# A change to a kernel

A Trainium2 kernel in Tile. Each change is traced through the code before it is run; then its result is given, and at the end why.

## The inputs

From the reference program:

~~~python
D_MODEL = 1024
BATCH = 1
SEQ = 1024
DEPTH = 2
CHUNK = 64
N_LEFT_CHUNKS = 8
BAND = (N_LEFT_CHUNKS + 1) * CHUNK
HEAD_DIM = 64
N_HEADS_A = 8
N_HEADS_B = 8
A_W = N_HEADS_A * HEAD_DIM
B_W = N_HEADS_B * HEAD_DIM
MIX_W = A_W + B_W
REL_CLIP = 256
Q_BLOCK = 128
LRU_WIDTH = D_MODEL
LRU_BLOCKS = 4
LRU_BLOCK_W = LRU_WIDTH // LRU_BLOCKS
CONV_WIDTH = 4
LRU_C = 8.0
D_FF = -(-(8 * D_MODEL) // (3 * 256)) * 256
RMS_EPS = 1e-6
N_ATTN_LAYERS = (DEPTH + 1) // 2
N_REC_LAYERS = DEPTH // 2
kernel_name = "hybrid_chunked_sb_rglru_trunk"
_drawn_inputs = setup_inputs
def setup_inputs(seed: int = 0) -> dict:
    key = jax.random.key(seed)
    ks = jax.random.split(key, 24)
    f32 = jnp.float32
    def nrm(k, shape, fan_in):
        return jax.random.normal(k, shape, f32) * (fan_in ** -0.5)
    def gain(k, shape):
        return 1.0 + 0.05 * jax.random.normal(k, shape, f32)
    u = jax.random.uniform(ks[12], (N_REC_LAYERS, LRU_WIDTH), f32, 0.9, 0.999)
    base = u ** (1.0 / LRU_C)
    lam = jnp.log(base) - jnp.log1p(-base)
    return {
        'x': jax.random.normal(ks[0], (BATCH, SEQ, D_MODEL), f32),
        'attn_w_in': nrm(ks[1], (N_ATTN_LAYERS, D_MODEL, 3 * MIX_W), D_MODEL),
        'attn_rel_bias': 0.2 * jax.random.normal(ks[2], (N_ATTN_LAYERS, N_HEADS_A, 2 * REL_CLIP + 1), f32),
        'attn_w_out': nrm(ks[3], (N_ATTN_LAYERS, MIX_W, D_MODEL), MIX_W),
        'rg_w_in': nrm(ks[4], (N_REC_LAYERS, D_MODEL, 2 * LRU_WIDTH), D_MODEL),
        'rg_conv_w': nrm(ks[5], (N_REC_LAYERS, CONV_WIDTH, 1, LRU_WIDTH), CONV_WIDTH),
        'rg_conv_b': 0.01 * jax.random.normal(ks[6], (N_REC_LAYERS, LRU_WIDTH), f32),
        'rg_w_a': nrm(ks[7], (N_REC_LAYERS, LRU_BLOCKS, LRU_BLOCK_W, LRU_BLOCK_W), LRU_BLOCK_W),
        'rg_b_a': 0.01 * jax.random.normal(ks[8], (N_REC_LAYERS, LRU_BLOCKS, LRU_BLOCK_W), f32),
        'rg_w_i': nrm(ks[9], (N_REC_LAYERS, LRU_BLOCKS, LRU_BLOCK_W, LRU_BLOCK_W), LRU_BLOCK_W),
        'rg_b_i': 0.01 * jax.random.normal(ks[10], (N_REC_LAYERS, LRU_BLOCKS, LRU_BLOCK_W), f32),
        'rg_lambda': lam,
        'rg_w_out': nrm(ks[11], (N_REC_LAYERS, LRU_WIDTH, D_MODEL), LRU_WIDTH),
        'norm_mix_pre': gain(ks[13], (DEPTH, D_MODEL)),
        'norm_mix_post': gain(ks[14], (DEPTH, D_MODEL)),
        'norm_ffn_pre': gain(ks[15], (DEPTH, D_MODEL)),
        'norm_ffn_post': gain(ks[16], (DEPTH, D_MODEL)),
        'ffn_w_gate': nrm(ks[17], (DEPTH, D_MODEL, D_FF), D_MODEL),
        'ffn_w_up': nrm(ks[18], (DEPTH, D_MODEL, D_FF), D_MODEL),
        'ffn_w_down': nrm(ks[19], (DEPTH, D_FF, D_MODEL), D_FF),
    }
def setup_inputs(seed=0):
    import zlib
    import numpy as np
    out = dict(_drawn_inputs(seed))
    spreads = {}
    factors = {'rg_b_a': 50.485, 'rg_b_i': 28.122}
    for name, (base, spread) in spreads.items():
        noise = np.random.default_rng([zlib.crc32(name.encode()), seed]).standard_normal(out[name].shape)
        drawn = base * np.exp(spread * noise) if base else spread * noise
        out[name] = __import__('jax').numpy.asarray(drawn.astype(out[name].dtype))
    for name, factor in factors.items():
        out[name] = (out[name] * factor).astype(out[name].dtype)
    return out
~~~

## The kernel

This version passes the check below. Parts that the changes do not touch are left out, as marked.

~~~python
from contextlib import ExitStack, contextmanager, nullcontext
import concourse.bass as bass
import concourse.tile as tile
from concourse import mybir
from concourse.masks import make_identity
from concourse._compat import with_exitstack
F32 = mybir.dt.float32
F32R = mybir.dt.float32r
BF16 = mybir.dt.bfloat16
AF = mybir.ActivationFunctionType
ALU = mybir.AluOpType
PSUM = bass.MemoryType.PSUM
P = 128
S = 1024
D = 1024
KT = D // P
HALF = 512
NT = S // P
FF = 2816
NF = FF // P
EPS = 1e-6
BIG = 1e30
class HiddenT:
    def __init__(self, trunk, pool):
        self.nc = trunk.nc
        self.half = [tuple(pool.tile([P, KT, HALF], F32R, tag="hT", bufs=4, name=trunk.uid("hT"))
                           for _ in range(2)) for _ in range(2)]
    def take(self, t, pst, scratch, pool):
        nc = self.nc
        tok = slice((t % 4) * P, (t % 4) * P + P)
        hh, hl = (h[:, :, tok] for h in self.half[t // 4])
        for q, ps in enumerate(pst):
            hi = hh[:, 4 * q:4 * q + 4]
            self.last = nc.scalar.copy(hi, ps).ins
            nc.vector.tensor_tensor(hl[:, 4 * q:4 * q + 4], ps, hi.bitcast(F32), op=ALU.subtract)
class HiddenS:
    GROUPS = ((0, 2), (2, 1), (3, 4))
    def __init__(self, trunk, pool):
        self.nc, self.uid = trunk.nc, trunk.uid
        self.g = [[pool.tile([P, n, 4, 512], F32R, tag=f"b{i}{z}", name=trunk.uid("hS"))
                   for z in range(2)] for i, (_, n) in enumerate(self.GROUPS)]
        self.f = {}
    def op(self, i, z, kt):
        for (i0, n), g in zip(self.GROUPS, self.g):
            if i0 <= i < i0 + n:
                return g[z][:, i - i0, kt, :]
    def take(self, t, ps, scratch, pool):
        nc = self.nc
        cols = slice((t % 4) * P, (t % 4) * P + P)
        def new(tag, bufs):
            return pool.tile([P, 2, 4, P], F32, tag=tag, bufs=bufs, name=self.uid(tag))
        def cast(o, x):
            self.last = nc.scalar.copy(o, x).ins
        def sub(o, x, y):
            nc.vector.tensor_tensor(o, x, y, op=ALU.subtract)
        def split(h, l, src):
            cast(h, src)
            sub(l, src, h.bitcast(F32))
        b0, b1, b2 = self.g
        if t < 4:
            f = self.f[t] = new("f", 2)
            for q in range(2):
                split(b0[0][:, q, :, cols], b0[1][:, q, :, cols], ps[q])
                cast(f[:, q], ps[q])
            return
        b12, b22 = ps
        f, e = self.f[t - 4], new("e", 1)
        cast(e[:, 1], b12)
        sub(f[:, 0], b12, f[:, 0])
        split(b1[0][:, 0, :, cols], b1[1][:, 0, :, cols], b22)
        sub(e[:, 1], b22, e[:, 1])
        sub(e[:, 0], b22, f[:, 0])
        sub(f[:, 1], f[:, 1], e[:, 0])
        for src, i in ((e, slice(1, 3)), (f, slice(0, 4, 3))):
            split(b2[0][:, i, :, cols], b2[1][:, i, :, cols], src)
class Trunk:
    def __init__(self, ctx, tc, io):
        self.ctx, self.tc, self.nc, self.io = ctx, tc, tc.nc, io
        nc = self.nc
        self.const = ctx.enter_context(tc.tile_pool(name="const", bufs=1))
        self.main = ctx.enter_context(tc.tile_pool(name="main", bufs=1))
        self.dram = ctx.enter_context(
            tc.tile_pool(name="dram", bufs=1, space=bass.MemoryType.DRAM))
        c = self.const
        self.ident = c.tile([P, P], F32, name="ident")
        make_identity(nc, self.ident)
        self.neghalf = c.tile([P, 1], F32, name="neghalf")
        nc.vector.memset(self.neghalf, -0.5)
        self.zero = c.tile([P, 1], F32, name="zero")
        nc.vector.memset(self.zero, 0.0)
        self.gcol = c.tile([P, 3, KT], F32, name="gcol")
# ... lines 92 to 94 left out
    def pool(self, name, side="left"):
        with self.tc.tile_pool(name=name, bufs=1, side=side, reuse_waits="tile") as p:
            yield p
    def uid(self, s):
        self.n += 1
        return f"{s}{self.n}"
    def split(self, src, a, b, gain=None):
        nc, m = self.nc, self.main
        raw = m.tile([P, 1024], F32, tag="raw", bufs=3, name=self.uid("raw"))
        nc.sync.dma_start(raw.rearrange("p (a b) -> p a b", a=a), src)
        if gain is not None:
            v = raw.rearrange("p (a b) -> p a b", a=a)
            nc.vector.tensor_tensor(v, v, gain.rearrange("p (a o) -> p a o", o=1).to_broadcast([P, a, b]),
                                    op=ALU.mult)
        hi = m.tile([P, 1024], F32R, tag="w", bufs=8, name=self.uid("whi"))
        lo = m.tile([P, 1024], F32R, tag="w", bufs=8, name=self.uid("wlo"))
        nc.scalar.copy(hi, raw)
        nc.vector.tensor_tensor(lo, raw, hi.bitcast(F32), op=ALU.subtract)
        return (hi.rearrange("p (a b) -> p a b", a=a),
                lo.rearrange("p (a b) -> p a b", a=a))
    def proj_T(self, ps, w, cols, hT, half):
        nc = self.nc
        wh, wl = w
        hh, hl = hT.half[half]
        for kt in range(KT):
            nc.tensor.matmul(ps, wh[:, kt, cols], hh[:, kt, :], start=kt == 0, stop=False)
            nc.tensor.matmul(ps, wh[:, kt, cols], hl[:, kt, :], start=False, stop=False)
            nc.tensor.matmul(ps, wl[:, kt, cols], hh[:, kt, :], start=False, stop=kt == KT - 1)
    def rstd(self, pool, parts, junk):
        nc = self.nc
        rs = pool.tile([P, 1], F32, tag="rs", bufs=4, name=self.uid("rs"))
        ss = [pool.tile([P, 1], F32, tag="ss", bufs=4, name=self.uid("ss")) for _ in parts]
        for p, o in zip(parts, ss):
            nc.scalar.activation(junk, p, AF.Square, accum_out=o)
        if len(parts) == 2:
            nc.gpsimd.tensor_tensor(ss[0], ss[0], ss[1], op=ALU.add)
        nc.gpsimd.tensor_scalar(rs, ss[0], 1.0 / D, EPS, op0=ALU.mult, op1=ALU.add)
        nc.gpsimd.tensor_tensor(rs, rs, self.neghalf, op=ALU.pow)
        return rs
    def gain(self, pool, tag, vec, bufs=1):
        g = pool.tile([P, D], F32, tag=tag, bufs=bufs, name=self.uid("g"))
        self.load(g, vec.rearrange("(o d) -> o d", o=1).to_broadcast([P, D]))
        return g
    def load(self, dst, src):
        if self.mark is None:
            return self.nc.sync.dma_start(dst, src)
        with self.tc.issue_after(self.mark):
            return self.nc.sync.dma_start(dst, src)
    def pre_norm(self, pool, x, h, g, sink, t, psum):
        nc = self.nc
        rs = self.rstd(pool, [x], h)
        if g is None:
            nc.scalar.activation(h, x, AF.Copy, scale=rs)
        else:
            nc.vector.scalar_tensor_tensor(h, x, rs, g, op0=ALU.mult, op1=ALU.mult)
        pst = []
        for q in range(2):
            ps = psum()
            for j in range(4):
                kt = 4 * q + j
                nc.tensor.transpose(ps[:, j * P:(j + 1) * P], h[:, kt * P:(kt + 1) * P], self.ident)
            pst.append(ps.rearrange("p (a b) -> p a b", a=4))
        sink.take(t, pst, h, pool)
    def post_norm(self, ms, mg, x_src, x_dst, t, gpost, sink, pool, g=None):
        nc = self.nc
        x = pool.tile([P, D], F32, tag="nx", bufs=2, name=self.uid("x"))
        self.load(x, x_src[t * P:(t + 1) * P, :])
        junk = pool.tile([P, D // len(ms)], BF16, tag="junk", bufs=1, name=self.uid("junk"))
        if mg is ms[0][1]:
            rs = self.rstd(pool, [m for _, m in ms], junk)
        for c, m in ms:
            nc.vector.tensor_tensor(mg[:, c], m, gpost[:, c], op=ALU.mult)
        if mg is not ms[0][1]:
            rs = self.rstd(pool, [m for _, m in ms], junk)
        nc.vector.scalar_tensor_tensor(x, mg, rs, x, op0=ALU.mult, op1=ALU.add)
        nc.sync.dma_start(x_dst[t * P:(t + 1) * P, :], x)
        if sink is not None:
            self.pre_norm(pool, x, mg, g, sink, t, self.psum_t)
    def attention(self, x_src, w_in, bias_t, o_dst, hT):
        nc, tc = self.nc, self.tc
        with ExitStack() as ctx:
            ap = ctx.enter_context(tc.tile_pool(name="att", bufs=1, reuse_waits="tile"))
            prp = ctx.enter_context(tc.tile_pool(name="attproj", bufs=1, space=PSUM, reuse_waits="tile"))
            pp = ctx.enter_context(tc.tile_pool(name="attp", bufs=1, space=PSUM, reuse_waits="tile"))
            def w_cols(c0, n):
                return w_in[:, c0:c0 + n].rearrange("(k p) c -> p k c", p=P)
            vbase = [1024, 1280, 2560, 2816]
            def v_weights(grp):
                wv = w_cols(vbase[grp], 256)
                return [self.split(wv[:, 4 * j:4 * j + 4, :], 4, 256) for j in range(2)]
            def v_tile(grp, w, vt, t2):
                ps = prp.tile([P, 512], F32, tag="proj", bufs=2, name=self.uid("psv"))
# ... lines 187 to 200 left out
            def v_alloc():
                return [ap.tile([P, NT, P], F32, tag="v", bufs=3, name=self.uid("v")) for _ in range(2)]
            def project(p):
                qb, kb = (p * P, 512 + p * P) if p < 4 else (1536 + (p - 4) * P, 2048 + (p - 4) * P)
                st = [[ap.tile([P, S], F32R, tag="st", bufs=12, name=self.uid("st"))
                       for _ in range(3)] for _ in range(2)]
                for which, c0 in ((0, qb), (1, kb)):
                    w = self.split(w_cols(c0, P), KT, P)
                    for half in range(2):
                        ps = prp.tile([P, 512], F32, tag="proj", bufs=2, name=self.uid("psq"))
# ... lines 211 to 227 left out
            def attend(p, st, vt):
                bias = [None, None]
                if p < 4:
                    for h in range(2):
                        b = ap.tile([P, 640], F32, tag="bias", bufs=2, name=self.uid("bias"))
# ... lines 233 to 237 left out
                for i in range(NT):
# ... lines 239 to 241 left out
                    if i % 4 == 0:
                        ops = pp.tile([P, 512], F32, tag="o", bufs=1, name=self.uid("pso"))
# ... lines 244 to 246 left out
                    for h in range(2):
                        qs, k1, k2 = st[h]
                        q = qs[:, i * P:(i + 1) * P]
                        if p < 4 and h == 1:
                            pr = ap.tile([P, 640], F32, tag="nata", bufs=3, name=self.uid("pr"))
                        else:
                            pr = ap.tile([P, 1024], F32, tag="nat", bufs=4, name=self.uid("pr"))
                        if p < 4:
                            mn = [ap.tile([P, 1], F32, tag="mn", bufs=8, name=self.uid("mn")) for _ in range(n_c)]
                            sm = ap.tile([P, 1], F32, tag="sm", bufs=4, name=self.uid("sm"))
                        for c in range(n_c):
                            if p == seq[-1] and h == 1:
                                sc = prp.tile([P, 512], F32, tag="proj", bufs=2, name=self.uid("sc"))[:, :w]
                            else:
                                sc = pp.tile([P, 512], F32, tag="sc", bufs=3, name=self.uid("sc"))[:, :w]
# ... lines 262 to 291 left out
                    for b0 in range(0, len(blocks), 4):
                        bl = blocks[b0:b0 + 4]
                        tr = pp.tile([P, 512], F32, tag="tr", bufs=2, name=self.uid("tr"))
                        pt = ap.tile([P, 512], F32, tag="pt", bufs=3, name=self.uid("pt"))
# ... lines 296 to 309 left out
                    if i % 4 == 3:
                        ob = ap.tile([P, 512], F32, tag="ob", bufs=1, name=self.uid("ob"))
# ... lines 312 to 316 left out
            for t in range(NT):
                x = ap.tile([P, D], F32, tag="st", bufs=12, name=self.uid("x0"))
# ... lines 319 to 323 left out
            for t, x in enumerate(xt):
                h = ap.tile([P, D], F32, tag="st", bufs=12, name=self.uid("h0"))
                with tc.issue_after(hT.last) if t == 1 else nullcontext():
                    self.pre_norm(ap, x, h, g, hT, t,
                                  lambda: pp.tile([P, 512], F32, tag="tr", bufs=2, name=self.uid("pst")))
# ... lines 329 to 341 left out
    def psum(self):
        return self.pp.tile([P, 512], F32, tag="mm", bufs=6, name=self.uid("ps"))
    def psum_t(self):
        return self.pp.tile([P, 512], F32, tag="tr", bufs=2, name=self.uid("pst"))
    def out_product(self, ap, aT, w, x_src, x_dst, gpost_v, g_v, sink, kts):
        nc = self.nc
        wv = [w[kt * P:(kt + 1) * P, :].rearrange("p (a b) -> p a b", a=2) for kt in range(KT)]
        def act(kt, ts, a):
            i = 0
            while i < len(ts):
                n = 1
                while i + n < len(ts) and ts[i + n] == ts[i] + n:
                    n += 1
                nc.sync.dma_start(a[:, i * P:(i + n) * P], aT[kt][:, ts[i] * P:(ts[i] + n) * P])
                i += n
            return a
        def matmuls(ps, passes, first, last):
            for n in range(2):
                for i, (x, y) in enumerate(passes):
                    nc.tensor.matmul(ps[n], x, y[:, n, :], start=first and i == 0,
                                     stop=last and i == len(passes) - 1)
        def norm(t, ps):
            mg = ap.tile([P, D], F32, tag="mg", bufs=2, name=self.uid("mg"))
            ms = [(slice(i * 512, (i + 1) * 512), p) for i, p in enumerate(ps)]
            self.post_norm(ms, mg, x_src, x_dst, t, gpost, sink, ap, g)
        gpost = g = None
        bufs = {"act": 2, "ah": 3, "al": 3}
        for ts in ((0, 1, 4), (2, 3, 5)):
            pst = [[self.psum() for _ in range(2)] for _ in range(3)]
            for kt in kts:
                if g is None and kt == kts[0]:
                    first = self.apool.tile([P, 3, 384], F32, tag="first", name=self.uid("first"))
                    a, ah, al = first[:, 0], first[:, 1].bitcast(F32R), first[:, 2].bitcast(F32R)
                else:
                    a, ah, al = (ap.tile([P, 384], F32 if n == "act" else F32R, tag=n, bufs=bufs[n], name=self.uid(n))
                                 for n in bufs)
                act(kt, ts, a)
                wh, wl = self.split(wv[kt], 2, 512)
                nc.scalar.copy(ah, a)
                nc.vector.tensor_tensor(al, a, ah.bitcast(F32), op=ALU.subtract)
                for t in range(3):
                    tok = slice(t * P, (t + 1) * P)
                    matmuls(pst[t], [(ah[:, tok], wh), (ah[:, tok], wl), (al[:, tok], wh)],
                            kt == kts[0], kt == kts[-1])
            if g is None:
                gpost = self.gain(ap, "gpost", gpost_v)
                g = self.gain(self.apool, "first", g_v)
            for i in ((0, 1, 2) if ts[0] == 0 else (0, 2, 1)):
                norm(ts[i], pst[i])
        rows, acts = [], []
        for i, kt in enumerate(kts):
            raw = self.main.tile([P, 2, 512], F32, tag="w", bufs=8, name=self.uid("raw"))
            nc.sync.dma_start(raw, wv[kt])
            rows.append(raw)
            n = ("ah", "al", "act")[i % 3]
            acts.append(act(kt, (6, 7), ap.tile([P, 384], F32, tag=n, bufs=bufs[n], name=self.uid("act"))[:, :2 * P]))
        for t in range(2):
            ps = [self.psum() for _ in range(2)]
            for i in range(KT):
                matmuls(ps, [(acts[i][:, t * P:(t + 1) * P], rows[i])], i == 0, i == KT - 1)
            norm(6 + t, ps)
    def gate_up(self, ap, hS, wg, wu, gO):
        nc, tt = self.nc, self.nc.vector.tensor_tensor
        n_op = [0]
        def operand(src):
            pool, tag, bufs = (self.main, "w", 8) if n_op[0] % 14 < 8 else (ap, "w2", 6)
            n_op[0] += 1
            t = pool.tile([P, 2, 4, P], F32R, tag=tag, bufs=bufs, name=self.uid("q"))
            self.last = nc.scalar.copy(t[:, 0], src).ins
            tt(t[:, 1], src, t[:, 0].bitcast(F32), op=ALU.subtract)
            return t
        def raw():
            return self.main.tile([P, 2, 4, P], F32, tag="raw", bufs=3, name=self.uid("raw"))
        def rows(w, k, c0, n):
            return w[k * 512:(k + 1) * 512, c0:c0 + n].rearrange("(k p) c -> p k c", p=P)
        def product(a, i):
            ps = self.psum()
            for kt in range(4):
                bh, bl = hS.op(i, 0, kt), hS.op(i, 1, kt)
                nc.tensor.matmul(ps, a[:, 0, kt, :], bh, start=kt == 0, stop=False)
                nc.tensor.matmul(ps, a[:, 0, kt, :], bl, start=False, stop=False)
                nc.tensor.matmul(ps, a[:, 1, kt, :], bh, start=False, stop=kt == 3)
            return ps
        def begin(w, j):
            r = raw()
            for k in range(2):
                nc.sync.dma_start(r[:, k], rows(w, k, j * 256, P))
            a11, a12 = operand(r[:, 0]), operand(r[:, 1])
            return product(a11, 0), product(a12, 1)
        def sums(p1, p2):
            c = [ap.tile([P, 512], F32, tag="c", bufs=11, name=self.uid("c")) for _ in range(4)]
            nc.scalar.copy(c[1], p1)
            tt(c[0], p2, c[1], op=ALU.add)
            return c
        def blocks(w, j, begun=None, after=None):
            a = []
            for k in range(2):
                r = raw().rearrange("p z k c -> p (z k c)").rearrange("p (k c) -> p k c", k=4)
                nc.sync.dma_start(r, rows(w, k, j * 256, 256))
                a.append(r)
            a11, a21 = a[0][:, :, 0:P], a[0][:, :, P:256]
            a12, a22 = a[1][:, :, 0:P], a[1][:, :, P:256]
            with self.tc.issue_after(after) if after else nullcontext():
                if begun is None:
                    begun = [product(operand(a11), 0), None]
                    begun[1] = product(operand(a12), 1)
                q = {}
                q["A22"] = operand(a22)
                tt(a22, a21, a22, op=ALU.add)
                tt(a21, a11, a21, op=ALU.subtract)
                tt(a11, a22, a11, op=ALU.subtract)
                q["S2"] = operand(a11)
                q["S3"] = operand(a21)
                q["S1"] = operand(a22)
                tt(a12, a12, a11, op=ALU.subtract)
                q["S4"] = operand(a12)
            c = sums(*begun) if len(begun) == 2 else begun
            _, u2, u3, c22 = c
            tt(u2, product(q["S2"], 4), u2, op=ALU.add)
            tt(u3, product(q["S3"], 5), u2, op=ALU.add)
            p5 = product(q["S1"], 3)
            tt(u2, p5, u2, op=ALU.add)
            tt(c22, p5, u3, op=ALU.add)
            tt(u2, product(q["S4"], 2), u2, op=ALU.add)
            tt(u3, product(q["A22"], 6), u3, op=ALU.add)
            return c
        begun = {}
        for i in range(4):
            w, j = (wg, wu)[i % 2], i // 2
            begun[i] = begin(w, j)
            if i < 2:
                begun[i] = sums(*begun[i])
        for j in range(NF // 2):
            cg = blocks(wg, j, begun.get(2 * j))
            for o in cg:
                nc.scalar.activation(o, o, AF.Silu)
            cu = blocks(wu, j, begun.get(2 * j + 1), hS.last if j == 0 else None)
            for o, u in zip(cg, cu):
                tt(o, u, o, op=ALU.mult)
            a11, a21, a12, a22 = cg
            s1, s2, s4, _ = cu
            tt(s1, a21, a22, op=ALU.add)
            tt(a21, a11, a21, op=ALU.subtract)
            tt(s2, s1, a11, op=ALU.subtract)
            tt(s4, a12, s2, op=ALU.subtract)
            for name, o in (("A11", a11), ("S2", s2), ("S3", a21), ("S1", s1), ("A22", a22),
                            ("S4", s4), ("A12", a12)):
                nc.sync.dma_start(gO[name][:, j] if name == "A12" else gO[name][j], o)
    def down(self, l, gO, x_src, x_dst, make_sink):
        nc, io = self.nc, self.io
        w = io["ffn_w_down"][l]
        NP = NF // 2
        tt = nc.vector.tensor_tensor
        def block(j, row, c0=0, n=D):
            return w[(2 * j + row) * P:(2 * j + row + 1) * P, c0:c0 + n]
        def split(pool, tag, bufs, src):
            t = pool.tile([P, 2, 512], F32R, tag=tag, bufs=bufs, name=self.uid("o"))
            nc.scalar.copy(t[:, 0], src)
            tt(t[:, 1], src, t[:, 0].bitcast(F32), op=ALU.subtract)
            return t
        def matmuls(ps, a, b, first, last):
            nc.tensor.matmul(ps, a[0], b[:, 0], start=first, stop=False)
            nc.tensor.matmul(ps, a[0], b[:, 1], start=False, stop=False)
            nc.tensor.matmul(ps, a[1], b[:, 0], start=False, stop=last)
        def product(operands, first=0):
            ps = [self.psum() for _ in range(4)]
            js = [*range(first, NP), *range(first)]
            for j in js:
                a, b = operands(j)
                for t in range(4):
                    tok = slice(t * P, (t + 1) * P)
                    matmuls(ps[t], (a[:, 0, tok], a[:, 1, tok]), b, j == js[0], j == js[-1])
            return ps
        main = self.main
        with self.pool(f"d{l}") as ap:
            m1, m2 = ([ap.tile([P, D], F32, tag="m", bufs=8, name=self.uid("m")) for _ in range(4)]
                      for _ in range(2))
            lo, hi = slice(0, 512), slice(512, D)
            with self.pool(f"da{l}", "right") as da:
                ts = [da.tile([P, 3, 512], F32, tag="t", bufs=NP, name=self.uid("t")) for _ in range(NP)]
                n_op = [0]
                def sp(src):
                    n_op[0] += 1
                    return split(*((ap, "wb", 4) if n_op[0] % 3 == 0 else (main, "w", 8)), src)
                def fetch(name, j, src=None):
                    r = main.tile([P, 2, 512], F32, tag="raw", bufs=3, name=self.uid("raw"))
                    self.mark = nc.sync.dma_start(r[:, 0], gO[name][j]).ins
                    if src is not None:
                        nc.sync.dma_start(r[:, 1], src)
                    return r[:, 0], r[:, 1]
                def rest(j):
                    self.load(ts[j][:, 0:2], block(j, 0).rearrange("p (a b) -> p a b", a=2))
                    tt(ts[j][:, 1], ts[j][:, 1], ts[j][:, 0], op=ALU.subtract)
                def p1(j):
                    a, b = fetch("A11", j, block(j, 0, 0, 512) if j < 4 else None)
                    if j >= 4:
                        b = ts[j][:, 0]
                        rest(j)
                    return sp(a), sp(b)
                def p6(j):
                    a, b22 = fetch("S2", j, block(j, 1, 512, 512))
                    tt(ts[j][:, 2], b22, ts[j][:, 1], op=ALU.subtract)
                    if 4 <= j < 8:
                        rest(j - 4)
                    return sp(a), sp(ts[j][:, 2])
                def p7(j):
                    t = ts[j][:, 0]
                    tt(t, ts[j][:, 2], t, op=ALU.subtract)
                    return sp(fetch("S3", j)[0]), sp(t)
                def p5(j):
                    return sp(fetch("S1", j)[0]), sp(ts[j][:, 1])
                def p4(j):
                    a, b21 = fetch("A22", j, block(j, 1, 0, 512))
                    tt(b21, ts[j][:, 2], b21, op=ALU.subtract)
                    return sp(a), sp(b21)
                for m, ps in zip(m1, product(p1)):
                    nc.scalar.copy(m[:, lo], ps)
                for m, ps in zip(m1, product(p6, 4)):
                    tt(m[:, hi], ps, m[:, lo], op=ALU.add)
                gpost = self.gain(ap, "gpost", io["norm_ffn_post"][l])
                for m, n, ps in zip(m1, m2, product(p7)):
                    tt(n[:, lo], ps, m[:, hi], op=ALU.add)
                for m, n, ps in zip(m1, m2, product(p5)):
                    tt(m[:, hi], ps, m[:, hi], op=ALU.add)
                    tt(n[:, hi], ps, n[:, lo], op=ALU.add)
                for n, ps in zip(m2, product(p4)):
                    tt(n[:, lo], n[:, lo], ps, op=ALU.subtract)
            with make_sink() as sink:
                def norm(r, a, m):
                    ms, mg = [(slice(0, D), m)], m
                    if r == 0 and sink is None:
                        ms = [(c, m[:, c]) for c in (hi, lo)]
                        mg = ap.tile([P, D], F32, tag="mg", bufs=1, name=self.uid("mg"))
                    self.post_norm(ms, mg, x_src, x_dst, 4 * r + a, gpost, sink, ap)
                for a in range(4):
                    norm(1, a, m2[a])
                def p3(j):
                    r = main.tile([P, 2, 512], F32, tag="raw", bufs=3, name=self.uid("raw"))
                    nc.sync.dma_start(r[:, 0], gO["S4"][j])
                    nc.sync.dma_start(r[:, 1], block(j, 1, 512, 512))
                    return split(main, "w", 8, r[:, 0]), split(ap, "wb", 4, r[:, 1])
                for m, ps in zip(m1, product(p3)):
                    tt(m[:, hi], ps, m[:, hi], op=ALU.add)
                b21 = []
                for j in range(NP):
                    if j % 2 == 0:
                        r = main.tile([P, 2, 512], F32, tag="raw", bufs=3, name=self.uid("raw"))
                    nc.sync.dma_start(r[:, j % 2], block(j, 1, 0, 512))
                    b21.append(split(*((main, "w", 8) if j < 6 else (ap, "wc", 5)), r[:, j % 2]))
                for a in range(4):
                    ops = []
                    for j in range(0, NP, 4):
                        n = min(4, NP - j)
                        r = ap.tile([P, 4, P], F32, tag="act", bufs=2, name=self.uid("act"))[:, :n]
                        self.load(r, gO["A12"][:, j:j + n, a * P:(a + 1) * P])
                        t = ap.tile([P, 2, 4, P], F32R, tag="wb", bufs=4, name=self.uid("o"))
# ... lines 598 to 606 left out
    def recurrent(self, ap, hT, yT):
        nc, io = self.nc, self.io
        w_in = io["rg_w_in"]
        ys = []
        cols = ap.tile([P, KT, 8], F32, name="cols")
        nc.sync.dma_start(cols, io["rg_cols"].rearrange("(k p) c -> p k c", p=P))
        lam = cols[:, :, 7]
        sp = ap.tile([P, KT], F32, name="sp")
        e1 = ap.tile([P, KT], F32, name="e1")
        ap.tile([P, KT], F32, name="edge_rg")
        l1 = ap.tile([P, KT], F32, name="l1")
        nc.scalar.activation(e1, lam, AF.Abs)
        nc.scalar.activation(e1, e1, AF.Exp, scale=-1.0)
# ... lines 620 to 625 left out
        psum = self.psum
        def w_load(c0):
            return self.split(w_in[:, c0:c0 + P].rearrange("(k p) c -> p k c", p=P), KT, P, self.gcol[:, 2])
        def act(*a, **k):
            with self.tc.issue_after(self.last) if self.last else nullcontext():
                self.last = nc.scalar.activation(*a, **k).ins
        self.last = None
        def tmp(z):
            return ap.tile([P, S], F32, tag="ri", bufs=5, name=self.uid("ri"))
        xcs = {}
        def xr(cs):
            ws = {c: w_load(1024 + c * P) for c in cs}
            carry = {c: ap.tile([P, 3], F32, tag="carry", bufs=4, name=self.uid("carry")) for c in cs}
            for c in cs:
                xcs[c] = [ap.tile([P, S], F32, tag="xc", bufs=3, name=self.uid("xc"))]
            for half in range(2):
                for c in cs:
                    xc = xcs[c][0]
                    xh, xl = [ap.tile([P, HALF], F32R, tag="xh", bufs=11, name=self.uid("xh"))
# ... lines 645 to 665 left out
        def gates(b):
# ... lines 667 to 692 left out
            for jt in range(2):
                c = 2 * b + jt
                r, i, a = ri[c, 0], ri[c, 1], xcs[c][0]
                a2 = ap.tile([P, S], F32, tag="y", bufs=8, name=self.uid("y"))
# ... lines 697 to 702 left out
        def gp(c):
            w = w_load(c * P)
            for half in range(2):
                hs = slice(half * HALF, (half + 1) * HALF)
                ps = psum()
                self.proj_T(ps, w, slice(0, P), hT, half)
                t = ap.tile([P, 512], F32, tag="gt", bufs=1, name=self.uid("gt"))
                act(t, ps, AF.Gelu_apprx_tanh)
                nc.vector.tensor_tensor(ys[c][:, hs], ys[c][:, hs], t, op=ALU.mult)
            nc.sync.dma_start(yT[c], ys[c])
# ... lines 713 to 723 left out
    def run(self, out, stop=None):
        io, tc, nc, ctx = self.io, self.tc, self.nc, self.ctx
        x = io["x"]
        oT = [self.dram.tile([P, S], F32, name=f"oT{p}") for p in range(8)]
        yT = [self.dram.tile([P, S], F32, name=f"yT{c}") for c in range(KT)]
        xs = [self.dram.tile([S, D], F32, name=f"xs{i}") for i in range(3)] + [out]
        if stop is not None:
            xs[stop] = out
        pool = self.pool
        ctx.enter_context(tc.tile_pool(name="edge", bufs=1, side="right")).tile([P, 48], F32, name="edge")
        with pool("h0", "right") as hp:
            self.attention(x, io["attn_w_in"], io["bias_t"], oT, HiddenT(self, hp))
        self.pp = ctx.enter_context(tc.tile_pool(name="pp", bufs=1, space=PSUM, reuse_waits="tile"))
        def ffn(l, hS):
            gO = {n: [self.dram.tile([P, 512], F32, name=f"g{n}_{l}_{j}") for j in range(NF // 2)]
                  for n in ("A11", "S2", "S3", "S1", "A22", "S4")}
            gO["A12"] = self.dram.tile([P, NF // 2, 512], F32, name=f"gA12_{l}")
            with pool(f"f{l}") as ap:
                self.gate_up(ap, hS, io["ffn_w_gate"][l], io["ffn_w_up"][l], gO)
            return gO
        self.apool = ctx.enter_context(tc.tile_pool(name="first", bufs=1, side="right", reuse_waits="tile"))
        nc.sync.dma_start(self.gcol, io["gcol"])
        with pool("s0") as sp:
            hS = HiddenS(self, sp)
            with pool("o0", "right") as ap:
                self.out_product(ap, oT,
                                 io["attn_w_out"], x, xs[0], io["norm_mix_post"][0],
                                 io["norm_ffn_pre"][0], hS, [4, 5, 6, 7, 0, 1, 2, 3])
            if stop == 0:
                return
            gO = ffn(0, hS)
        with ExitStack() as c:
            sinks = []
            @contextmanager
            def sink():
                sinks.append(HiddenT(self, c.enter_context(pool("h1", "right"))))
                yield sinks[0]
            self.down(0, gO, xs[0], xs[1], sink)
            if stop == 1:
                return
            with pool("rg") as ap:
                self.recurrent(ap, sinks[0], yT)
        with pool("s1") as sp:
            hS = HiddenS(self, sp)
            with pool("o2", "right") as ap:
                self.out_product(ap, yT,
                                 io["rg_w_out"], xs[1], xs[2], io["norm_mix_post"][1],
                                 io["norm_ffn_pre"][1], hS, list(range(KT)))
            if stop == 2:
                return
            gO = ffn(1, hS)
        self.down(1, gO, xs[2], xs[3], nullcontext)
@with_exitstack
def trunk_kernel(ctx: ExitStack, tc: tile.TileContext, io, out, stop=None):
    Trunk(ctx, tc, io).run(out, stop)
def layout(inputs):
    import numpy as np
    a = {k: np.ascontiguousarray(v) for k, v in inputs.items()}
    o = {"x": a["x"][0], "attn_w_in": a["attn_w_in"][0], "attn_w_out": a["attn_w_out"][0],
         "rg_w_in": a["rg_w_in"][0], "rg_w_out": a["rg_w_out"][0]}
    idx = np.clip(768 + np.arange(P)[:, None] - np.arange(640)[None, :], 0, 512)
    o["bias_t"] = a["attn_rel_bias"][0][:, idx]
    o["rg_cols"] = np.concatenate(
        [a["rg_conv_w"][0, :, 0, :].T, a["rg_conv_b"][0][:, None], a["rg_b_a"][0].reshape(D, 1),
         a["rg_b_i"][0].reshape(D, 1), a["rg_lambda"][0][:, None]], axis=1)
    o["rg_w_ai"] = np.stack([a["rg_w_a"][0], a["rg_w_i"][0]], axis=1)
    o["gcol"] = np.concatenate([a["norm_ffn_pre"], a["norm_mix_pre"][1:]]).reshape(3, KT, P).transpose(2, 0, 1)
    for n in ("norm_mix_pre", "norm_mix_post", "norm_ffn_pre", "norm_ffn_post", "ffn_w_gate", "ffn_w_up", "ffn_w_down"):
        o[n] = a[n]
    return {k: np.ascontiguousarray(v) for k, v in o.items()}
def kernel(**inputs):
    import concourse.bacc as _bacc
    import concourse.tile as _tile
    from concourse import mybir as _mybir
    from concourse.bass_utils import run_bass_kernel_spmd as _run
    nc = _bacc.Bacc("TRN2", target_bir_lowering=False, num_devices=1)
    arrays, io = {}, {}
    for name, a in layout(inputs).items():
        arrays[f"in_{name}_dram"] = a
        io[name] = nc.dram_tensor(f"in_{name}_dram", a.shape, _mybir.dt.from_np(a.dtype), kind="ExternalInput").ap()
    out = nc.dram_tensor("out_0_dram", (S, D), F32, kind="ExternalOutput").ap()
    with _tile.TileContext(nc, schedule_with_timeline_sim=True) as tc:
        trunk_kernel(tc, io, out)
    r = _run(nc, [arrays], core_ids=[0])
    return r.results[0]["out_0_dram"].reshape(1, S, D)
~~~

## The check

Each version is built for the chip and then run in the instruction-level simulator with its race detector on. The run must end, and the outputs must be finite and agree with the reference within bounds. A version can fail by a data race, a semaphore race, a deadlock, NaN or inf, wrong values, a read of memory that it has not written, or a refusal by the build. The simulator fills memory that was never written with NaN and refuses most reads of bytes that still belong to an earlier tile. Tile gives a tile its slot at its first write; tiles of one tag take their slots in the order in which the code first writes them, while other ready work may be reordered; a deadlock over slots is found when the kernel is built.

## Change 1, to the kernel above

~~~diff
--- before.py
+++ after.py
@@ -57,14 +57,15 @@
             cast(h, src)
             sub(l, src, h.bitcast(F32))
         b0, b1, b2 = self.g
-        if t < 4:
-            f = self.f[t] = new("f", 2)
+        if t >= 4:
+            f = self.f[t - 4] = new("f", 1) if t == 7 else (
+                b2[(t - 4) // 2][:, t % 2 * 2:t % 2 * 2 + 2, :, 3 * P:].bitcast(F32))
             for q in range(2):
                 split(b0[0][:, q, :, cols], b0[1][:, q, :, cols], ps[q])
                 cast(f[:, q], ps[q])
             return
         b12, b22 = ps
-        f, e = self.f[t - 4], new("e", 1)
+        f, e = self.f[t], new("e", 1)
         cast(e[:, 1], b12)
         sub(f[:, 0], b12, f[:, 0])
         split(b1[0][:, 0, :, cols], b1[1][:, 0, :, cols], b22)
@@ -155,7 +156,7 @@
                 nc.tensor.transpose(ps[:, j * P:(j + 1) * P], h[:, kt * P:(kt + 1) * P], self.ident)
             pst.append(ps.rearrange("p (a b) -> p a b", a=4))
         sink.take(t, pst, h, pool)
-    def post_norm(self, ms, mg, x_src, x_dst, t, gpost, sink, pool, g=None):
+    def post_norm(self, ms, mg, x_src, x_dst, t, gpost, sink, pool):
         nc = self.nc
         x = pool.tile([P, D], F32, tag="nx", bufs=2, name=self.uid("x"))
         self.load(x, x_src[t * P:(t + 1) * P, :])
@@ -169,7 +170,7 @@
         nc.vector.scalar_tensor_tensor(x, mg, rs, x, op0=ALU.mult, op1=ALU.add)
         nc.sync.dma_start(x_dst[t * P:(t + 1) * P, :], x)
         if sink is not None:
-            self.pre_norm(pool, x, mg, g, sink, t, self.psum_t)
+            self.pre_norm(pool, x, mg, None, sink, t, self.psum_t)
     def attention(self, x_src, w_in, bias_t, o_dst, hT):
         nc, tc = self.nc, self.tc
         with ExitStack() as ctx:
@@ -343,7 +344,7 @@
         return self.pp.tile([P, 512], F32, tag="mm", bufs=6, name=self.uid("ps"))
     def psum_t(self):
         return self.pp.tile([P, 512], F32, tag="tr", bufs=2, name=self.uid("pst"))
-    def out_product(self, ap, aT, w, x_src, x_dst, gpost_v, g_v, sink, kts):
+    def out_product(self, ap, aT, w, x_src, x_dst, gpost_v, sink, kts):
         nc = self.nc
         wv = [w[kt * P:(kt + 1) * P, :].rearrange("p (a b) -> p a b", a=2) for kt in range(KT)]
         def act(kt, ts, a):
@@ -361,15 +362,15 @@
                     nc.tensor.matmul(ps[n], x, y[:, n, :], start=first and i == 0,
                                      stop=last and i == len(passes) - 1)
         def norm(t, ps):
-            mg = ap.tile([P, D], F32, tag="mg", bufs=2, name=self.uid("mg"))
+            mg = ap.tile([P, D], F32, tag="mg", bufs=3, name=self.uid("mg"))
             ms = [(slice(i * 512, (i + 1) * 512), p) for i, p in enumerate(ps)]
-            self.post_norm(ms, mg, x_src, x_dst, t, gpost, sink, ap, g)
-        gpost = g = None
+            self.post_norm(ms, mg, x_src, x_dst, t, gpost, sink, ap)
+        gpost = None
         bufs = {"act": 2, "ah": 3, "al": 3}
-        for ts in ((0, 1, 4), (2, 3, 5)):
+        for ts in ((4, 5, 0), (6, 7, 1)):
             pst = [[self.psum() for _ in range(2)] for _ in range(3)]
             for kt in kts:
-                if g is None and kt == kts[0]:
+                if gpost is None and kt == kts[0]:
                     first = self.apool.tile([P, 3, 384], F32, tag="first", name=self.uid("first"))
                     a, ah, al = first[:, 0], first[:, 1].bitcast(F32R), first[:, 2].bitcast(F32R)
                 else:
@@ -383,37 +384,47 @@
                     tok = slice(t * P, (t + 1) * P)
                     matmuls(pst[t], [(ah[:, tok], wh), (ah[:, tok], wl), (al[:, tok], wh)],
                             kt == kts[0], kt == kts[-1])
-            if g is None:
+            if gpost is None:
                 gpost = self.gain(ap, "gpost", gpost_v)
-                g = self.gain(self.apool, "first", g_v)
-            for i in ((0, 1, 2) if ts[0] == 0 else (0, 2, 1)):
-                norm(ts[i], pst[i])
+            for t, ps in zip(ts, pst):
+                norm(t, ps)
         rows, acts = [], []
         for i, kt in enumerate(kts):
             raw = self.main.tile([P, 2, 512], F32, tag="w", bufs=8, name=self.uid("raw"))
             nc.sync.dma_start(raw, wv[kt])
             rows.append(raw)
             n = ("ah", "al", "act")[i % 3]
-            acts.append(act(kt, (6, 7), ap.tile([P, 384], F32, tag=n, bufs=bufs[n], name=self.uid("act"))[:, :2 * P]))
+            acts.append(act(kt, (2, 3), ap.tile([P, 384], F32, tag=n, bufs=bufs[n], name=self.uid("act"))[:, :2 * P]))
         for t in range(2):
             ps = [self.psum() for _ in range(2)]
             for i in range(KT):
                 matmuls(ps, [(acts[i][:, t * P:(t + 1) * P], rows[i])], i == 0, i == KT - 1)
-            norm(6 + t, ps)
-    def gate_up(self, ap, hS, wg, wu, gO):
+            norm(2 + t, ps)
+    def gate_up(self, ap, hS, wg, wu, gain, gO):
         nc, tt = self.nc, self.nc.vector.tensor_tensor
+        rings = [("w", 8)] * 8 + [("w2", 6)] * 6
         n_op = [0]
-        def operand(src):
-            pool, tag, bufs = (self.main, "w", 8) if n_op[0] % 14 < 8 else (ap, "w2", 6)
+        def operand(src, scaled=True):
+            tag, bufs = rings[n_op[0] % 14]
             n_op[0] += 1
-            t = pool.tile([P, 2, 4, P], F32R, tag=tag, bufs=bufs, name=self.uid("q"))
-            self.last = nc.scalar.copy(t[:, 0], src).ins
-            tt(t[:, 1], src, t[:, 0].bitcast(F32), op=ALU.subtract)
+            t = (self.main if tag == "w" else ap).tile([P, 2, 4, P], F32R, tag=tag, bufs=bufs, name=self.uid("q"))
+            if scaled:
+                nc.scalar.copy(t[:, 0], src)
+                tt(t[:, 1], src, t[:, 0].bitcast(F32), op=ALU.subtract)
+            else:
+                src, k0 = src
+                for k in range(4):
+                    g = gain[:, k0 + k:k0 + k + 1]
+                    nc.scalar.activation(t[:, 0, k], src[:, k], AF.Copy, scale=g)
+                    nc.vector.scalar_tensor_tensor(t[:, 1, k], src[:, k], g, t[:, 0, k].bitcast(F32),
+                                                   op0=ALU.mult, op1=ALU.subtract)
             return t
-        def raw():
-            return self.main.tile([P, 2, 4, P], F32, tag="raw", bufs=3, name=self.uid("raw"))
-        def rows(w, k, c0, n):
-            return w[k * 512:(k + 1) * 512, c0:c0 + n].rearrange("(k p) c -> p k c", p=P)
+        def raw(w, k, c0, n, into=None):
+            src = w[k * 512:(k + 1) * 512, c0:c0 + n].rearrange("(k p) c -> p k c", p=P)
+            if into is None:
+                into = self.main.tile([P, 4, n], F32, tag="raw", bufs=3, name=self.uid("raw"))
+            nc.sync.dma_start(into, src)
+            return into
         def product(a, i):
             ps = self.psum()
             for kt in range(4):
@@ -423,59 +434,62 @@
                 nc.tensor.matmul(ps, a[:, 1, kt, :], bh, start=False, stop=kt == 3)
             return ps
         def begin(w, j):
-            r = raw()
+            r = self.main.tile([P, 2, 4, P], F32, tag="raw", bufs=3, name=self.uid("raw"))
+            a = [operand((raw(w, k, j * 256, P, r[:, k]), 4 * k), False) for k in range(2)]
+            return product(a[0], 0), product(a[1], 1)
+        def blocks(w, j, begun, silu, after=None):
+            a = [raw(w, k, j * 256, 256) for k in range(2)]
             for k in range(2):
-                nc.sync.dma_start(r[:, k], rows(w, k, j * 256, P))
-            a11, a12 = operand(r[:, 0]), operand(r[:, 1])
-            return product(a11, 0), product(a12, 1)
-        def sums(p1, p2):
-            c = [ap.tile([P, 512], F32, tag="c", bufs=11, name=self.uid("c")) for _ in range(4)]
-            nc.scalar.copy(c[1], p1)
-            tt(c[0], p2, c[1], op=ALU.add)
-            return c
-        def blocks(w, j, begun=None, after=None):
-            a = []
-            for k in range(2):
-                r = raw().rearrange("p z k c -> p (z k c)").rearrange("p (k c) -> p k c", k=4)
-                nc.sync.dma_start(r, rows(w, k, j * 256, 256))
-                a.append(r)
+                with self.tc.issue_after(after) if after else nullcontext():
+                    for i in range(4):
+                        nc.scalar.activation(a[k][:, i], a[k][:, i], AF.Copy, scale=gain[:, 4 * k + i:4 * k + i + 1])
             a11, a21 = a[0][:, :, 0:P], a[0][:, :, P:256]
             a12, a22 = a[1][:, :, 0:P], a[1][:, :, P:256]
-            with self.tc.issue_after(after) if after else nullcontext():
-                if begun is None:
-                    begun = [product(operand(a11), 0), None]
-                    begun[1] = product(operand(a12), 1)
-                q = {}
-                q["A22"] = operand(a22)
-                tt(a22, a21, a22, op=ALU.add)
-                tt(a21, a11, a21, op=ALU.subtract)
-                tt(a11, a22, a11, op=ALU.subtract)
-                q["S2"] = operand(a11)
-                q["S3"] = operand(a21)
-                q["S1"] = operand(a22)
-                tt(a12, a12, a11, op=ALU.subtract)
-                q["S4"] = operand(a12)
-            c = sums(*begun) if len(begun) == 2 else begun
-            _, u2, u3, c22 = c
-            tt(u2, product(q["S2"], 4), u2, op=ALU.add)
+            q = {}
+            if begun is None:
+                q["A11"] = operand(a11)
+                q["A12"] = operand(a12)
+            q["A22"] = operand(a22)
+            tt(a22, a21, a22, op=ALU.add)
+            tt(a21, a11, a21, op=ALU.subtract)
+            tt(a11, a22, a11, op=ALU.subtract)
+            q["S2"] = operand(a11)
+            q["S3"] = operand(a21)
+            q["S1"] = operand(a22)
+            tt(a12, a12, a11, op=ALU.subtract)
+            q["S4"] = operand(a12)
+            c = [ap.tile([P, 512], F32, tag="c", bufs=11, name=self.uid("c")) for _ in range(4)]
+            c11, u2, u3, c22 = c
+            if begun is None:
+                begun = product(q["A11"], 0), product(q["A12"], 1)
+            if isinstance(begun, tuple):
+                nc.scalar.copy(u2, begun[0])
+                tt(c11, begun[1], u2, op=ALU.add)
+                p1, sum = u2, c11
+            else:
+                p1, sum = begun[:, 0], begun[:, 1]
+            tt(u2, product(q["S2"], 4), p1, op=ALU.add)
             tt(u3, product(q["S3"], 5), u2, op=ALU.add)
             p5 = product(q["S1"], 3)
             tt(u2, p5, u2, op=ALU.add)
             tt(c22, p5, u3, op=ALU.add)
             tt(u2, product(q["S4"], 2), u2, op=ALU.add)
             tt(u3, product(q["A22"], 6), u3, op=ALU.add)
+            if silu:
+                for o, x in zip(c, (sum, u2, u3, c22)):
+                    nc.scalar.activation(o, x, AF.Silu)
             return c
-        begun = {}
-        for i in range(4):
-            w, j = (wg, wu)[i % 2], i // 2
-            begun[i] = begin(w, j)
-            if i < 2:
-                begun[i] = sums(*begun[i])
+        begun = [begin((wg, wu)[i % 2], i // 2) for i in range(2)]
+        first = self.main.tile([P, 2, 512], F32, tag="w", bufs=8, name=self.uid("first"))
+        begun += [begin((wg, wu)[i % 2], 1) for i in range(2)]
+        nc.scalar.copy(first[:, 0], begun[0][0])
+        tt(first[:, 1], begun[0][1], first[:, 0], op=ALU.add)
+        begun[0] = first
+        n_op[0] = 8
         for j in range(NF // 2):
-            cg = blocks(wg, j, begun.get(2 * j))
-            for o in cg:
-                nc.scalar.activation(o, o, AF.Silu)
-            cu = blocks(wu, j, begun.get(2 * j + 1), hS.last if j == 0 else None)
+            b = begun[2 * j:2 * j + 2] if j < 2 else (None, None)
+            cg = blocks(wg, j, b[0], True)
+            cu = blocks(wu, j, b[1], False, hS.last if j == 0 else None)
             for o, u in zip(cg, cu):
                 tt(o, u, o, op=ALU.mult)
             a11, a21, a12, a22 = cg
@@ -572,7 +586,7 @@
                     if r == 0 and sink is None:
                         ms = [(c, m[:, c]) for c in (hi, lo)]
                         mg = ap.tile([P, D], F32, tag="mg", bufs=1, name=self.uid("mg"))
-                    self.post_norm(ms, mg, x_src, x_dst, 4 * r + a, gpost, sink, ap)
+                    self.post_norm(ms, mg, x_src, x_dst, 4 * (1 - r) + a, gpost, sink, ap)
                 for a in range(4):
                     norm(1, a, m2[a])
                 def p3(j):
@@ -739,7 +753,7 @@
                   for n in ("A11", "S2", "S3", "S1", "A22", "S4")}
             gO["A12"] = self.dram.tile([P, NF // 2, 512], F32, name=f"gA12_{l}")
             with pool(f"f{l}") as ap:
-                self.gate_up(ap, hS, io["ffn_w_gate"][l], io["ffn_w_up"][l], gO)
+                self.gate_up(ap, hS, io["ffn_w_gate"][l], io["ffn_w_up"][l], self.gcol[:, l], gO)
             return gO
         self.apool = ctx.enter_context(tc.tile_pool(name="first", bufs=1, side="right", reuse_waits="tile"))
         nc.sync.dma_start(self.gcol, io["gcol"])
@@ -748,7 +762,7 @@
             with pool("o0", "right") as ap:
                 self.out_product(ap, oT,
                                  io["attn_w_out"], x, xs[0], io["norm_mix_post"][0],
-                                 io["norm_ffn_pre"][0], hS, [4, 5, 6, 7, 0, 1, 2, 3])
+                                 hS, [4, 5, 6, 7, 0, 1, 2, 3])
             if stop == 0:
                 return
             gO = ffn(0, hS)
@@ -768,7 +782,7 @@
             with pool("o2", "right") as ap:
                 self.out_product(ap, yT,
                                  io["rg_w_out"], xs[1], xs[2], io["norm_mix_post"][1],
-                                 io["norm_ffn_pre"][1], hS, list(range(KT)))
+                                 hS, list(range(KT)))
             if stop == 2:
                 return
             gO = ffn(1, hS)
@@ -788,7 +802,7 @@
          a["rg_b_i"][0].reshape(D, 1), a["rg_lambda"][0][:, None]], axis=1)
     o["rg_w_ai"] = np.stack([a["rg_w_a"][0], a["rg_w_i"][0]], axis=1)
     o["gcol"] = np.concatenate([a["norm_ffn_pre"], a["norm_mix_pre"][1:]]).reshape(3, KT, P).transpose(2, 0, 1)
-    for n in ("norm_mix_pre", "norm_mix_post", "norm_ffn_pre", "norm_ffn_post", "ffn_w_gate", "ffn_w_up", "ffn_w_down"):
+    for n in ("norm_mix_pre", "norm_mix_post", "norm_ffn_post", "ffn_w_gate", "ffn_w_up", "ffn_w_down"):
         o[n] = a[n]
     return {k: np.ascontiguousarray(v) for k, v in o.items()}
 def kernel(**inputs):
~~~

### Trace

1. The hunks, in order.
- `HiddenS.take`: tokens `t >= 4` now fill `b0` and stash `f`. For t = 4, 5, 6 the stash is an F32 view of `b2` columns 384 to 511; for t = 7 it is tag `f`, bufs 1 (was 2).
- `post_norm`: `g` is dropped, and `pre_norm` gets `None`.
- `out_product`: `mg` bufs go from 2 to 3. The token order becomes 4, 5, 0, 6, 7, 1, 2, 3. The gain tile under tag `first` is removed.
- `gate_up`: it takes `gain`. `operand` gets a scaling branch, `raw` is reshaped, and `blocks` scales the weights in place. `sums` is removed. Four `begin` calls run, and only `begun[0]` is evacuated, into a new tile `first` of tag `w`. Tags touched: `w` (8), `w2` (6), `raw` (3), `c` (11), PSUM `mm` (6).
- `down`: the token index becomes `4 * (1 - r) + a`.
- `run` and `layout`: `self.gcol[:, l]` is passed, and `norm_ffn_pre` is dropped as a separate input.

2. Is the stash overwritten before it is read? `b2[z]` has shape [P, 4, 4, 512].
- t = 4 uses `b2[0][:, 0:2, :, 384:]`, t = 5 uses `b2[0][:, 2:4, :, 384:]`, t = 6 uses `b2[1][:, 0:2, :, 384:]`. Each is [P, 2, 4, 128], the shape of `new`, and they are disjoint.
- `cast(f[:, q], ps[q])` writes both halves. The readers are t = 0, 1, 2, each after its writer in the order 4, 5, 0, 6, 7, 1, 2, 3.
- Those readers write `b2` at columns 0:128, 128:256 and 256:384. Of the splits into `b2`, only that of t = 3 writes 384:512; it comes last and uses the separate `f` tile from t = 7.

The aliasing holds. The Trainium skill does not say whether F32 writes into an F32R tile are accepted by the build, so that point stays open.

3. Do the token halves still match? `b0` now holds tokens 512 to 1023, so `m1` belongs to tiles 4 to 7 and `m2` to tiles 0 to 3. `norm(1, a, m2[a])` gives `4 * 0 + a`, which agrees. The r = 0 call is not printed, and lines 598 to 606 of `down` are left out.

4. Is the gain right and written? `gcol[p, l, kt]` is `norm_ffn_pre[l][kt*128 + p]`. Weight row `k*512 + i*128 + p` has kt = 4k + i, and both `gain[:, k0 + k]` with `k0 = 4 * k` and `gain[:, 4 * k + i]` pick that column. `nc.sync.dma_start(self.gcol, io["gcol"])` precedes `ffn`. The scale is an SBUF [P, 1] pointer on ScalarE and VectorE, both legal. The scaling `scalar_tensor_tensor` has all inputs starting at partition 0.

5. Space. In pool `o0`, `mg` gains 4096 bytes and `f` (2·4·128·4 = 4096 bytes) loses one buffer, so the net is zero. Tag `first` in `apool` stays at 3·384·4 = 4608 bytes. `raw` as [P, 4, 256] and the new `first` as [P, 2, 512] are 4096 bytes each, the existing slot sizes. PSUM is still 6 + 2 banks. Nothing grows.

6. Tag `w` during the four `begin` calls. Operands 0 to 7 all use `w`, because `rings[0..7]` is `("w", 8)`.
- `first` is declared after the second `begin`, but its first write, `nc.scalar.copy(first[:, 0], begun[0][0])`, follows operand 7. It is the ninth `w` tile.
- Does it get a slot? Once written, operand 0 is read only by `product(a[0], 0)` of the first `begin`, which takes the first `mm` tile and finishes. That slot frees.
- The fourth `begin`'s `raw` tile reuses the first one's slot once operands 0 and 1 are written.

So `first` is written.

7. Tag `mm` during the same calls, numbering the tiles from the start of `gate_up`.
- `begun[0]` = mm1, mm2; `begun[1]` = mm3, mm4; `begun[2]` = mm5, mm6. All six slots are taken.
- `begun[3]` = mm7, mm8 must wait. The copy into `first[:, 0]` releases mm1, and `tt(first[:, 1], begun[0][1], first[:, 0], ...)` releases mm2.
- mm7 and mm8 take those two slots. Live now: mm3 to mm8, six of six.

The removed code ran `sums` for `i < 2`. That released four PSUM tiles into `c` tiles, left four live and kept two slots free. The `begun[1]` evacuation has moved into `blocks(wu, 0, ...)`.

8. Trip j = 0, `cg = blocks(wg, 0, first, True)`. With `n_op[0] = 8` the five operands go to `w2` (indices 8 to 12), which fits in 6. `begun` is a tile, so the `else` branch runs and writes nothing. The first write to any `c` tile is `tt(u2, product(q["S2"], 4), p1, op=ALU.add)`, which needs mm9. mm9 follows mm7 and mm8 in tag order, so it cannot take the slots that mm1 and mm2 released.

9. Who can release one of mm3 to mm8?
- mm3 is read only by `nc.scalar.copy(u2, begun[0])` in `blocks(wu, 0)`, and mm4 only by `tt(c11, begun[1], u2, ...)` there.
- mm5 and mm6 are read by the same two lines in `blocks(wg, 1)`, and mm7 and mm8 in `blocks(wu, 1)`.

Every one of these readers is the first write of a tile of tag `c`. Could the scheduler hoist the copy of mm3, since its input is ready and `c` has 11 free slots? Tiles of one tag are first written in the order the code writes them. The code writes `cg`'s `u2`, `u3`, `c22` and `c11` before `cu`'s `u2`. The hoist is therefore barred.

The cycle: `cg.u2` needs mm9; mm9 needs a slot from mm3 to mm8; each release needs a later `c` tile's first write; that write comes after `cg.u2`'s. No schedule breaks it.

10. The remaining places.
- In the tuple branch, `c11` reads `u2` before `tt(u2, ..., p1)` updates it in place; both are VectorE instructions with a tracked dependency.
- The Silu for j = 0 reads `first[:, 1]` and writes `c11`. The tile branch occurs only with `silu` true, so `c11` is always written.
- Trips j = 2 to 10 evacuate their two products directly after making them and hold few `mm` tiles.
- `issue_after(hS.last)` covers the ScalarE scalings of `wu` at j = 0, and `hS.last` belongs to `out_product`, which does not depend on them.

11. Weighing. Steps 2 to 6 and 10 show no fault in the printed lines. One point is open: a build check on F32 writes into the F32R `b2`, which the printed lines cannot settle. The slot cycle of steps 7 to 9, between tags `mm` and `c`, follows from printed lines on every schedule and is met in layer 0 while the kernel is built. The forecast is a deadlock over slots, found at build.

Verdict before the run: it deadlocks (chance of passing: 6 in 100).

### Result

The version deadlocked.

~~~text
DeadlockException: Deadlock detected!
Tile ps1304_6811 (needed by I-6812, InstMatmult from kernel.py::432) is waiting for a slot of tag 'mm' of pool 'pp' (bufs=6); all of that tag's slots are held by ps1280_6653, ps1281_6666, ps1286_6701, ps1287_6714, ps1291_6748, ps1292_6761.
Tile q1330_7033 (needed by I-7034, InstTensorCopy from kernel.py::412) is waiting for a slot of tag 'w' of pool 'main' (bufs=8); all of that tag's slots are held by first1282_6679, q1312_6904, q1313_6907, q1314_6910, q1315_6914, q1327_7021, q1328_7027, q1329_7030.
Tile q1331_7037 (needed by I-7038, InstTensorCopy from kernel.py::412) is waiting for a slot of tag 'w2' of pool 'f0' (bufs=6); all of that tag's slots are held by q1295_6788, q1296_6794, q1297_6797, q1298_6800, q1299_6804, q1311_6898.
Tile raw1357_7244 (needed by I-7245, InstDMACopy from kernel.py::426) is waiting for a slot of tag 'raw' of pool 'main' (bufs=3); all of that tag's slots are held by raw1326_7011, raw1341_7121, raw1342_7123.
If the tiles on a line above must be live at the same time, raise bufs= for their tag or give some of them another tag.
  line 819, in kernel: with _tile.TileContext(nc, schedule_with_timeline_sim=True) as tc:
~~~

## Trying a fix

Step 9 found this cycle. `ps1304` is its mm9; holders `ps1280`/`ps1281`, `ps1286`/`ps1287` and `ps1291`/`ps1292` are mm3 to mm8; `w`, `w2` and `raw` queue behind. Evacuating only `begun[0]` is the fault; `begun[1]` must enter `c` before `cg`'s first write.

~~~diff
--- before.py
+++ after.py
@@ -438,4 +438,6 @@
             a = [operand((raw(w, k, j * 256, P, r[:, k]), 4 * k), False) for k in range(2)]
             return product(a[0], 0), product(a[1], 1)
+        def c_tiles():
+            return [ap.tile([P, 512], F32, tag="c", bufs=11, name=self.uid("c")) for _ in range(4)]
         def blocks(w, j, begun, silu, after=None):
             a = [raw(w, k, j * 256, 256) for k in range(2)]
@@ -459,5 +461,5 @@
             tt(a12, a12, a11, op=ALU.subtract)
             q["S4"] = operand(a12)
-            c = [ap.tile([P, 512], F32, tag="c", bufs=11, name=self.uid("c")) for _ in range(4)]
+            c = begun if isinstance(begun, list) else c_tiles()
             c11, u2, u3, c22 = c
             if begun is None:
@@ -466,4 +468,5 @@
                 nc.scalar.copy(u2, begun[0])
                 tt(c11, begun[1], u2, op=ALU.add)
+            if isinstance(begun, (tuple, list)):
                 p1, sum = u2, c11
             else:
@@ -486,4 +489,8 @@
         tt(first[:, 1], begun[0][1], first[:, 0], op=ALU.add)
         begun[0] = first
+        c = c_tiles()
+        nc.scalar.copy(c[1], begun[1][0])
+        tt(c[0], begun[1][1], c[1], op=ALU.add)
+        begun[1] = c
         n_op[0] = 8
         for j in range(NF // 2):
~~~

`begun[1]` now leaves mm3 and mm4 before `cg` writes any `c` tile, so four `mm` tiles stay live and two slots serve the products of trip 0, as in the passing version. Tag `c` holds eight tiles over that trip, of 11, and `c11` of `cu` is written. No bytes are added. The remaining risk is a fault that the deadlock hid, foremost the F32 stash inside the F32R `b2`, or an order over `w` and `raw`. Chance of passing: 83 in 100.

The patched version was refused by the build.

~~~text
DOES NOT COMPILE: [INTERNAL_ERROR] [NCC_INLA001] Unhandled exception with message: === BIR verification failed ===
Reason: Instruction output is consumed by FP32r matmult I-6818 but is not rounded to FP32r
Instruction: I-5897
Opcode: TensorCopy
Instruction Source: (TensorCopy: I-5897)Source Kernel "kernel:"File "kernel.py",line 53
Output index: 0
Argument AP:
Access Pattern: [[8192,128],[512,4],[1,128]]
Offset: 384
Memory Location: {hS1058_5604}@SB<0,111392>(128x32768)#Internal DebugInfo: <hS1058_5604||[128, 4, 4, 512]>
[cut]
~~~

### A second try, on top of the first

The deadlock is gone; it hid the point that step 2 left open. The message is cut. Line 53 is `self.last = nc.scalar.copy(o, x).ins`. The named tile `hS1058`, `[128, 4, 4, 512]`, is `b2[0]`; offset 384 with pattern `[512,4],[1,128]` is its first block at `3 * P:`, so I-5897 is `cast(f[:, q], ps[q])` for t = 4, q = 0. The `bitcast(F32)` view makes that output F32, while an FP32r matmult reads the tile; the later rounded write at t = 3 does not excuse it. The repair here keeps unrounded data out of `b2`. The two planes of `b0` already hold those tokens' value as high plus low part, in the same `cols`, so takes 0 to 3 can read them. In this version's order of takes, separate stashes would need three live buffers and more space.

~~~diff
--- before.py
+++ after.py
@@ -40,5 +40,4 @@
         self.g = [[pool.tile([P, n, 4, 512], F32R, tag=f"b{i}{z}", name=trunk.uid("hS"))
                    for z in range(2)] for i, (_, n) in enumerate(self.GROUPS)]
-        self.f = {}
     def op(self, i, z, kt):
         for (i0, n), g in zip(self.GROUPS, self.g):
@@ -59,18 +58,18 @@
         b0, b1, b2 = self.g
         if t >= 4:
-            f = self.f[t - 4] = new("f", 1) if t == 7 else (
-                b2[(t - 4) // 2][:, t % 2 * 2:t % 2 * 2 + 2, :, 3 * P:].bitcast(F32))
             for q in range(2):
                 split(b0[0][:, q, :, cols], b0[1][:, q, :, cols], ps[q])
-                cast(f[:, q], ps[q])
             return
         b12, b22 = ps
-        f, e = self.f[t], new("e", 1)
+        f, e = new("f", 1), new("e", 1)
+        h, l = (b[:, :, :, cols].bitcast(F32) for b in b0)
         cast(e[:, 1], b12)
-        sub(f[:, 0], b12, f[:, 0])
+        sub(f[:, 0], b12, h[:, 0])
+        sub(f[:, 0], f[:, 0], l[:, 0])
         split(b1[0][:, 0, :, cols], b1[1][:, 0, :, cols], b22)
         sub(e[:, 1], b22, e[:, 1])
         sub(e[:, 0], b22, f[:, 0])
-        sub(f[:, 1], f[:, 1], e[:, 0])
+        sub(f[:, 1], h[:, 1], e[:, 0])
+        nc.vector.tensor_tensor(f[:, 1], f[:, 1], l[:, 1], op=ALU.add)
         for src, i in ((e, slice(1, 3)), (f, slice(0, 4, 3))):
             split(b2[0][:, i, :, cols], b2[1][:, i, :, cols], src)
~~~

Every write into the `HiddenS` tiles now has an F32R output, so the refusal should go for all three stashes. `f` keeps one buffer, lives inside one take and adds no bytes; `mg` keeps three. The sums use the same high plus low values that the `b0` products use, so only the rounding of the low part is added, a small risk against the bounds. Another refusal or value fault that the build stopped short of remains possible. Chance of passing: 85 in 100.

The patched version passed the check.

The run confirms both repairs together: the build accepts the writes, no deadlock remains and the values stay within bounds; the patched version was not run on a chip. The patch cures both faults. It gives up the stash in `b2` and keeping `begun[1]` in PSUM, and adds two VectorE operations to each take of tiles 0 to 3, while each take of tiles 4 to 7 loses its two ScalarE casts into the stash. The added operations also round their results in F32, so the rounding of the low part is not the only rounding added. "`begun[1]` must enter `c`" is too strong: a `w` tile like `first` would also free the two slots, although `blocks` as it stands would then leave `c11` unwritten when `silu` is false.

## Why change 1 failed

The rule that decides the deadlock comes from the check's description: a tile gets its slot at its first write, and tiles of one tag are first written in code order. Before the change, `sums` for `i < 2` copied two pairs of products out of PSUM, which left two of the six `mm` slots free.

The build's rule for the second fault is that a result which a ScalarE or VectorE instruction copies or computes into a tile that an FP32r matmult reads must be rounded to FP32r, even where a later rounded write covers it. Before the change, the stash had its own F32 tag `f`, which no matmult reads.

The deadlock is found in the `TileContext` that builds the program, so it left nothing for a chip to run.

On a chip. The build stops while the instructions are being ordered, so no program exists and nothing reaches a chip.

The trace in hindsight. Steps 7 to 9 decided the first result, and their count holds. Step 3 rested partly on left-out lines of `down` and said so.

The doubt that step 2 left open was a real second fault. Its account of lifetimes answers whether the stash is overwritten too early, but the build looks at how the tile is written, and it refused the F32 writes into `b2` once the deadlock was gone. Those writes are in the printed lines, so step 11 was wrong that step 2 shows no fault there. The patched version no longer has that stash. Its pass covers the values of the patched lines, not those of the stash as first written.

To carry over. When a change defers the evacuation of early PSUM products, count the tag's live tiles against `bufs` at the next first write of a tile of that tag. If all slots are held, check whether every releasing read must itself wait for the waiting product, through its data or, as here, because it is the first write of a tile that tag order places after one that needs that product. When a change parks F32 data in a tile that FP32r matmuls read, check the output dtype of every write as well as the lifetimes.
